# Overlapping the first q projection with the value projection at the start of the second layer's mixer, with a split value evacuation and one more weight ring slot

A Trainium2 kernel in Tile, reviewed for correctness before it was run.

## The reference

~~~python
import jax, jax.numpy as jnp
from jax import lax
import numpy as np
D_MODEL = 1024
BATCH = 1
SEQ = 512
DEPTH = 2
D_MIX = D_MODEL
ATTN_WIDTH = D_MIX // 2
ATTN_HEAD_DIM = 64
ATTN_HEADS = ATTN_WIDTH // ATTN_HEAD_DIM
DILATED_PATTERNS = ((128, 1), (512, 4), (2048, 16))
ROPE_THETA = 10000.0
MLSTM_WIDTH = D_MIX - ATTN_WIDTH
MLSTM_HEADS = 4
MLSTM_HEAD_DIM = MLSTM_WIDTH // MLSTM_HEADS
MLSTM_CHUNK = 128
MLSTM_CONV = 5
PROJ_COLS = 3 * ATTN_WIDTH + 4 * MLSTM_WIDTH + 4 * MLSTM_HEADS
D_FF = ((8 * D_MODEL // 3 + 255) // 256) * 256
FFN_CONV = 3
NORM_EPS = 1e-6
NEG_INF = -1e30
kernel_name = 'hybrid_dilated_attn_mlstm_convffn'
def rms_norm(x, g):
    xf = x.astype(jnp.float32)
    y = xf * lax.rsqrt(jnp.mean(xf * xf, axis=-1, keepdims=True) + NORM_EPS)
    return (y * g.astype(jnp.float32)).astype(x.dtype)
def depthwise_conv_centred(x, w, b):
    k = w.shape[0]
    pad = k // 2
    s = x.shape[1]
    xp = jnp.pad(x, ((0, 0), (pad, pad), (0, 0)))
    out = xp[:, 0:s] * w[0]
    for j in range(1, k):
        out = out + xp[:, j:j + s] * w[j]
    return out + b
def apply_rotary(t):
    s, dh = t.shape[2], t.shape[3]
    inv_freq = ROPE_THETA ** (-jnp.arange(0, dh, 2, dtype=jnp.float32) / dh)
    ang = jnp.arange(s, dtype=jnp.float32)[:, None] * inv_freq[None, :]
    cos, sin = jnp.cos(ang), jnp.sin(ang)
    t1, t2 = t[..., :dh // 2], t[..., dh // 2:]
    return jnp.concatenate([t1 * cos - t2 * sin, t2 * cos + t1 * sin], axis=-1)
def dilated_window_branch(q, k, v, window, dilation):
    b, h, s, dh = q.shape
    half = window // (2 * dilation)
    blk = half
    n_sub = s // dilation
    nb = -(-n_sub // blk)
    lp = nb * blk
    def to_sub(t):
        return jnp.swapaxes(t.reshape(b, h, n_sub, dilation, dh), 2, 3)
    qs = jnp.pad(to_sub(q), ((0, 0), (0, 0), (0, 0), (0, lp - n_sub), (0, 0)))
    kpad = ((0, 0), (0, 0), (0, 0), (blk, lp - n_sub + blk), (0, 0))
    ks = jnp.pad(to_sub(k), kpad)
    vs = jnp.pad(to_sub(v), kpad)
    def band(t):
        return jnp.concatenate(
            [t[:, :, :, i * blk:i * blk + lp].reshape(b, h, dilation, nb, blk, dh) for i in range(3)], axis=4)
    qb = qs.reshape(b, h, dilation, nb, blk, dh)
    kb, vb = band(ks), band(vs)
    scores = jnp.einsum('bhrnqe,bhrnke->bhrnqk', qb, kb) * (dh ** -0.5)
    qi = jnp.arange(nb)[:, None] * blk + jnp.arange(blk)[None, :]
    ki = jnp.arange(nb)[:, None] * blk - blk + jnp.arange(3 * blk)[None, :]
    off = ki[:, None, :] - qi[:, :, None]
    valid = (jnp.abs(off) <= half) & (ki[:, None, :] >= 0) & (ki[:, None, :] < n_sub)
    scores = jnp.where(valid, scores, NEG_INF)
    m = jnp.max(scores, axis=-1, keepdims=True)
    p = jnp.exp(scores - m)
    den = jnp.sum(p, axis=-1)
    out = jnp.einsum('bhrnqk,bhrnke->bhrnqe', p, vb) / den[..., None]
    lse = m[..., 0] + jnp.log(den)
    out = jnp.swapaxes(out.reshape(b, h, dilation, lp, dh)[:, :, :, :n_sub], 2, 3).reshape(b, h, s, dh)
    lse = jnp.swapaxes(lse.reshape(b, h, dilation, lp)[:, :, :, :n_sub], 2, 3).reshape(b, h, s)
    return out, lse
def dilated_attention(q, k, v):
    outs, lses = [], []
    for window, dilation in DILATED_PATTERNS:
        o, l = dilated_window_branch(q, k, v, window, dilation)
        outs.append(o)
        lses.append(l)
    wts = jax.nn.softmax(jnp.stack(lses, axis=0), axis=0)
    out = wts[0][..., None] * outs[0]
    for i in range(1, len(outs)):
        out = out + wts[i][..., None] * outs[i]
    return out
def mlstm_direction(q, k, v, log_i, log_f):
    b, h, s, dh = q.shape
    ch = MLSTM_CHUNK
    nc = s // ch
    k = k * (dh ** -0.5)
    def chunks(t):
        return jnp.moveaxis(t.reshape(b, h, nc, ch, *t.shape[3:]), 2, 0)
    causal = jnp.tril(jnp.ones((ch, ch), dtype=bool))
    def step(carry, xs):
        c_st, n_st, m_st = carry
        qc, kc, vc, lic, lfc = xs
        bcum = jnp.cumsum(lfc, axis=-1)
        dlog = bcum[..., :, None] - bcum[..., None, :] + lic[..., None, :]
        dlog = jnp.where(causal, dlog, NEG_INF)
        inter = bcum + m_st[..., None]
        m_t = jnp.maximum(inter, jnp.max(dlog, axis=-1))
        sc = jnp.einsum('bhte,bhse->bhts', qc, kc) * jnp.exp(dlog - m_t[..., None])
        g = jnp.exp(inter - m_t)
        num = jnp.einsum('bhts,bhsf->bhtf', sc, vc) + g[..., None] * jnp.einsum('bhte,bhef->bhtf', qc, c_st)
        den = jnp.sum(sc, axis=-1) + g * jnp.einsum('bhte,bhe->bht', qc, n_st)
        h_t = num / jnp.maximum(jnp.abs(den), jnp.exp(-m_t))[..., None]
        b_last = bcum[..., -1]
        wlog = b_last[..., None] - bcum + lic
        m_new = jnp.maximum(b_last + m_st, jnp.max(wlog, axis=-1))
        wexp = jnp.exp(wlog - m_new[..., None])
        decay = jnp.exp(b_last + m_st - m_new)
        c_new = decay[..., None, None] * c_st + jnp.einsum('bhs,bhse,bhsf->bhef', wexp, kc, vc)
        n_new = decay[..., None] * n_st + jnp.einsum('bhs,bhse->bhe', wexp, kc)
        return (c_new, n_new, m_new), h_t
    init = (jnp.zeros((b, h, dh, dh), jnp.float32), jnp.zeros((b, h, dh), jnp.float32),
            jnp.zeros((b, h), jnp.float32))
    _, hs = lax.scan(step, init, (chunks(q), chunks(k), chunks(v), chunks(log_i), chunks(log_f)))
    return jnp.moveaxis(hs, 0, 2).reshape(b, h, s, dh)
def hybrid_mixer(hn, w_in, mlstm_conv_w, mlstm_conv_b, mlstm_gate_b, mlstm_head_g, w_out):
    b, s, _ = hn.shape
    f32 = jnp.float32
    sizes = [ATTN_WIDTH] * 3 + [MLSTM_WIDTH] * 4 + [4 * MLSTM_HEADS]
    split_at = np.cumsum(sizes)[:-1].tolist()
    aq, ak, av, mq, mk, mv, mo, gates = jnp.split(hn @ w_in, split_at, axis=-1)
    def heads(t, n):
        return jnp.transpose(t.astype(f32).reshape(b, s, n, -1), (0, 2, 1, 3))
    q = apply_rotary(heads(aq, ATTN_HEADS))
    k = apply_rotary(heads(ak, ATTN_HEADS))
    v = heads(av, ATTN_HEADS)
    attn = dilated_attention(q, k, v)
    attn = jnp.transpose(attn, (0, 2, 1, 3)).reshape(b, s, ATTN_WIDTH).astype(hn.dtype)
    qk = jax.nn.silu(depthwise_conv_centred(jnp.concatenate([mq, mk], axis=-1), mlstm_conv_w, mlstm_conv_b))
    mq, mk = jnp.split(qk, 2, axis=-1)
    q = heads(mq, MLSTM_HEADS)
    k = heads(mk, MLSTM_HEADS)
    v = heads(mv, MLSTM_HEADS)
    g = (gates + mlstm_gate_b).astype(f32).reshape(b, s, 4, MLSTM_HEADS)
    g = jnp.transpose(g, (2, 0, 3, 1))
    h_fwd = mlstm_direction(q, k, v, g[0], jax.nn.log_sigmoid(g[1]))
    flip = lambda t: jnp.flip(t, axis=2)
    h_bwd = flip(mlstm_direction(flip(q), flip(k), flip(v), flip(g[2]), flip(jax.nn.log_sigmoid(g[3]))))
    hm = h_fwd + h_bwd
    hm = hm * lax.rsqrt(jnp.mean(hm * hm, axis=-1, keepdims=True) + NORM_EPS)
    hm = jnp.transpose(hm, (0, 2, 1, 3)).reshape(b, s, MLSTM_WIDTH)
    mlstm = (hm * mlstm_head_g.astype(f32) * jax.nn.sigmoid(mo.astype(f32))).astype(hn.dtype)
    return jnp.concatenate([attn, mlstm], axis=-1) @ w_out
def conv_ffn(hn, w_up, conv_w, conv_b, w_down):
    u = depthwise_conv_centred(hn @ w_up, conv_w, conv_b)
    gate, val = jnp.split(u, 2, axis=-1)
    return (jax.nn.gelu(gate, approximate=True) * val) @ w_down
def setup_inputs(seed: int = 0) -> dict:
    key = jax.random.key(seed)
    ks = jax.random.split(key, 16)
    def nrm(k, shape, scale):
        return jax.random.normal(k, shape, jnp.float32) * scale
    base = jnp.stack([jnp.zeros((MLSTM_HEADS,), jnp.float32),
                      jnp.linspace(3.0, 6.0, MLSTM_HEADS, dtype=jnp.float32)], axis=0)
    gate_b = (nrm(ks[5], (DEPTH, 2, 2, MLSTM_HEADS), 0.1) + base[None, None]).reshape(DEPTH, 4 * MLSTM_HEADS)
    return {
        'x': nrm(ks[0], (BATCH, SEQ, D_MODEL), 1.0),
        'mix_pre_g': 1.0 + nrm(ks[1], (DEPTH, D_MODEL), 0.02),
        'w_in': nrm(ks[2], (DEPTH, D_MODEL, PROJ_COLS), D_MODEL ** -0.5),
        'mlstm_conv_w': nrm(ks[3], (DEPTH, MLSTM_CONV, 2 * MLSTM_WIDTH), MLSTM_CONV ** -0.5),
        'mlstm_conv_b': nrm(ks[4], (DEPTH, 2 * MLSTM_WIDTH), 0.02),
        'mlstm_gate_b': gate_b,
        'mlstm_head_g': 1.0 + nrm(ks[6], (DEPTH, MLSTM_WIDTH), 0.02),
        'w_out': nrm(ks[7], (DEPTH, D_MIX, D_MODEL), D_MIX ** -0.5),
        'mix_post_g': 1.0 + nrm(ks[8], (DEPTH, D_MODEL), 0.02),
        'ffn_pre_g': 1.0 + nrm(ks[9], (DEPTH, D_MODEL), 0.02),
        'w_up': nrm(ks[10], (DEPTH, D_MODEL, 2 * D_FF), D_MODEL ** -0.5),
        'ffn_conv_w': nrm(ks[11], (DEPTH, FFN_CONV, 2 * D_FF), FFN_CONV ** -0.5),
        'ffn_conv_b': nrm(ks[12], (DEPTH, 2 * D_FF), 0.02),
        'w_down': nrm(ks[13], (DEPTH, D_FF, D_MODEL), D_FF ** -0.5),
        'ffn_post_g': 1.0 + nrm(ks[14], (DEPTH, D_MODEL), 0.02),
    }
def reference(x, mix_pre_g, w_in, mlstm_conv_w, mlstm_conv_b, mlstm_gate_b, mlstm_head_g, w_out,
              mix_post_g, ffn_pre_g, w_up, ffn_conv_w, ffn_conv_b, w_down, ffn_post_g):
    for l in range(DEPTH):
        mixed = hybrid_mixer(rms_norm(x, mix_pre_g[l]), w_in[l], mlstm_conv_w[l], mlstm_conv_b[l],
                             mlstm_gate_b[l], mlstm_head_g[l], w_out[l])
        x = x + rms_norm(mixed, mix_post_g[l])
        ff = conv_ffn(rms_norm(x, ffn_pre_g[l]), w_up[l], ffn_conv_w[l], ffn_conv_b[l], w_down[l])
        x = x + rms_norm(ff, ffn_post_g[l])
    return x
_drawn_inputs = setup_inputs
def setup_inputs(seed=0):
    import zlib
    import numpy as np
    out = dict(_drawn_inputs(seed))
    spreads = {}
    factors = {'mlstm_conv_b': 3.234, 'ffn_post_g': 3.52}
    for name, (base, spread) in spreads.items():
        noise = np.random.default_rng([zlib.crc32(name.encode()), seed]).standard_normal(out[name].shape)
        drawn = base * np.exp(spread * noise) if base else spread * noise
        out[name] = __import__('jax').numpy.asarray(drawn.astype(out[name].dtype))
    for name, factor in factors.items():
        out[name] = (out[name] * factor).astype(out[name].dtype)
    return out
~~~

## The kernel before

This version passed the check below.

Parts that the change does not touch are left out, as marked.

~~~python
from collections import deque
from contextlib import ExitStack
import concourse.bass as bass
import concourse.tile as tile
from concourse import mybir
from concourse._compat import with_exitstack
F32 = mybir.dt.float32
F32R = mybir.dt.float32r
I32 = mybir.dt.int32
AF = mybir.ActivationFunctionType
ALU = mybir.AluOpType
AX = mybir.AxisListType
PSUM = bass.MemoryType.PSUM
P = 128
T = 512
D = 1024
KT = D // P
DEPTH = 2
NT = T // P
FF = 2816
FT = FF // P
EPS = 1e-6
RAW = 3
LINE = 256
RING = 3
HD = 128
KSC = HD ** -0.5
SUM1, ROW1, SUM2, ROW2 = [int(t * 2400) for t in (0.6, 3.3, 2, 8)]
RS = -1024.0 / 27.0
C0, C1 = 5.0029696, -3.3363007
ORDER = ["Vqabk", "aqbkV", "qkVab", "qabkV"]
AR = [.55, None, None, .65]
VC = 2 * P + 16
PC = {}
# ... lines 35 to 39 left out
NPC = _o
CC = {}
# ... lines 42 to 46 left out
NCC = _o
NC0 = CC["tri_f"]
NC1 = CC["rowmask"]
class Lines:
    def __init__(self, pool, small, bufs=1):
        self.pool, self.small, self.bufs = pool, small, bufs
    def tile(self, shape, dtype, bufs=None, **kw):
        bufs = bufs or self.bufs
# ... lines 55 to 57 left out
        if n * 4 < LINE:
            return self.small.tile(shape, dtype, bufs=bufs, **kw)
        if n * 4 % LINE == 0:
            return self.pool.tile(shape, dtype, bufs=bufs, **kw)
        flat = self.pool.tile([shape[0], -(-n * 4 // LINE) * LINE // 4], dtype, bufs=bufs, **kw)[:, 0:n]
        if len(shape) == 2:
            return flat
        names = "abcd"[:len(shape) - 1]
        return flat.rearrange(f"p ({' '.join(names)}) -> p {' '.join(names)}", **dict(zip(names, shape[1:-1])))
@with_exitstack
def tile_hybrid_block(ctx: ExitStack, tc: tile.TileContext, xt, w_in, w_v, w_out, w_up, w_down, par, cst, out):
    nc = tc.nc
    pool = lambda name, **kw: ctx.enter_context(tc.tile_pool(name=name, bufs=1, **kw))
    big, small = pool("big"), pool("small")
    big.tile([P, 32], F32, name="fill")
    small.tile([P, 56], F32, name="fill_small")
    const, sm = Lines(big, small), Lines(big, small, 2)
    base = const
    wraw_p, whi_p, wlo_p = Lines(big, small, RAW), Lines(big, small, RING), Lines(big, small, RING)
    pp = pool("pp", space=PSUM)
    def mm_ps():
        return pp.tile([P, T], F32, tag="mm", bufs=3, name="mm")
    turn_ps = [0]
    def mm4_ps():
        turn_ps[0] += 1
        return o_ps() if turn_ps[0] % 4 == 3 else mm_ps()
    def s_ps():
        return pp.tile([P, T], F32, tag="s", bufs=2, name="s")
    def t_ps():
        return pp.tile([P, T], F32, tag="t", bufs=2, name="t")
    def o_ps():
        return pp.tile([P, T], F32, tag="o", bufs=1, name="o")
    f32v = lambda ap: ap.bitcast(F32)
    def lo_part(dst, src, hi):
        nc.vector.tensor_tensor(out=dst, in0=src, in1=f32v(hi), op=ALU.subtract)
    prm = [const.tile([P, NPC], F32, name=f"par{l}") for l in range(DEPTH)]
    xb = [base.tile([P, 2, T], F32, name=f"x{k}") for k in range(KT // 2)]
    x = [xb[k // 2][:, k % 2, :] for k in range(KT)]
    c0 = const.tile([P, NC0], F32, name="c0")
# ... lines 97 to 99 left out
    ones = const.tile([P, P], F32, name="ones")
    nc.gpsimd.memset(ones, 1.0)
    mean = const.tile([P, 1], F32, name="mean")
    nc.gpsimd.memset(mean, 1.0 / D)
    g05 = {}
    def gains(l):
        g05[l] = const.tile([P, 4], F32, name=f"g05_{l}")
# ... lines 107 to 109 left out
    for l in range(DEPTH):
        of = "".join(o.replace("V", "VV") for o in ORDER) + "mmmm"
        for m in range(28):
            if of[m] == "V":
                moving.add(len(plan))
            if m < 2:
                gated.add(len(plan))
                plan.append(w_v[l, m])
            else:
                plan.append(w_in[l, m])
        for m in range(8):
            plan.append(w_out[l, m])
        for m in range(44):
            plan.append(w_up[l, m])
        for m in range(8):
            plan += [w_down[l, m, :, 0:8, :], w_down[l, m, :, 8:16, :], w_down[l, m, :, 16:22, :]]
# ... lines 126 to 128 left out
    def load_raw():
# ... lines 130 to 134 left out
        raw = wraw_p.tile([P, 4 * VC], F32, tag="wraw", name="wraw")
        raw = raw[:, 0:nk * plan[i].shape[2]].rearrange("p (k m) -> p k m", k=nk)
        nc.sync.dma_start(out=raw, in_=plan[i])
        raw_q.append((raw, nk, i))
    def split_w(alloc=None):
        if not raw_q:
# ... lines 141 to 143 left out
        if i in gated:
            hi, lo = (q.tile([P, 4 * VC], F32R, tag=t, name=t).rearrange("p (k c) -> p k c", k=4)
                      for q, t in ((whi_p, "whi"), (wlo_p, "wlo")))
            nc.scalar.copy(out=hi, in_=raw)
            lo_part(lo, raw, hi)
# ... lines 149 to 152 left out
        while k < nk:
            if alloc is None:
                o = 16 if i in moving else 0
                hi, lo = (q.tile([P, 4 * VC], F32R, tag=t, name=t)[:, o:o + 8 * P].rearrange("p (k c) -> p k c", k=8)
                          for q, t in ((whi_p, "whi"), (wlo_p, "wlo")))
            else:
                hi, lo, n = alloc()
# ... lines 160 to 167 left out
        return parts
    def take():
        return ready.popleft() if ready else split_w()
    def prefetch(n):
        while len(ready) < n and raw_q:
            ready.append(split_w())
    due = []
    clock = [0, None]
    def later(rows, fn):
        due.append((clock[0] + rows, fn))
    def settle(all=False):
        due.sort(key=lambda e: e[0])
        while due and (all or due[0][0] <= clock[0]):
            with tc.issue_after(clock[1]):
                due.pop(0)[1]()
    def mac(ps, w, kk, rhs, first, last, cols=None):
        settle()
        clock[0] += 3 * (T if cols is None else cols.stop - cols.start)
        hi, lo = w[kk]
# ... lines 187 to 192 left out
    class Stream:
        def __init__(self, rate):
            self.normal = rate
            self.gens = deque()
            self.due = 0.0
        def start(self, gen, rate=None):
            self.gens.append((gen, rate or self.normal))
        def step(self):
            while self.gens:
                if next(self.gens[0][0], "end") != "end":
                    return True
                self.gens.popleft()
            return False
# ... lines 206 to 215 left out
    def rsqrt(ms, n):
        y = sm.tile([P, n], F32, tag=f"rs_y{n}", name="rs_y")
        a = sm.tile([P, n], F32, tag=f"rs_a{n}", name="rs_a")
# ... lines 219 to 225 left out
    def rsqrt_cols(ms):
        y = sm.tile([P, 2], F32, tag="rs_y2", bufs=4, name="rs_y")
        a = sm.tile([P, 2], F32, tag="rs_a2", name="rs_a")
# ... lines 229 to 240 left out
    HW_ = T // 2
    halves = [slice(0, HW_), slice(HW_, T)]
    class Stats:
        def __init__(self, own, tag):
            self.own, self.tag = own, tag
            self.acc = sm.tile([P, T], F32, tag="acc", name="acc")
            self.sp = [None, None]
            self.late = []
        def add(self, src, n, hf):
# ... lines 250 to 253 left out
            if hf is None:
                sq = sm.tile([P, T], F32, tag="sq", bufs=1, name="sq")
            else:
                tag = self.tag + ("l" if self.tag == "sqq" and n >= KT - self.own else "")
                sq = sm.tile([P, HW_], F32, tag=tag, bufs=2, name=tag)
# ... lines 259 to 278 left out
        def rstd(self, hf):
            ss = sm.tile([P, 2], F32, tag="ss", bufs=4, name="ss")
# ... lines 281 to 284 left out
    def row_of(r, ps):
        for t in range(2):
            nc.tensor.matmul(out=ps[:, t * P:(t + 1) * P], lhsT=r[:, t:t + 1].broadcast_to([P, P]), rhs=ident_rs,
                             start=True, stop=True)
        return ps
    def act_parts(k):
        hi = base.tile([P, T], F32R, tag=f"xh{k}", name="ah")
        lo = base.tile([P, T], F32R, tag=f"xl{k}", name="al")
        return hi, lo
    def pre_operand(g, k, ops, st, hf):
        parts_of(g, k, ops, hf)
        st.add(x[k][:, slice(0, T) if hf is None else halves[hf]], k, hf)
    def parts_of(g, k, ops, hf):
        cols = slice(0, T) if hf is None else halves[hf]
        hi, lo = ops[k][0][:, cols], ops[k][1][:, cols]
        xk = x[k][:, cols]
        nc.scalar.activation(out=hi, in_=xk, func=AF.Copy, scale=g)
        nc.vector.scalar_tensor_tensor(out=lo, in0=xk, scalar=g, in1=f32v(hi), op0=ALU.mult, op1=ALU.subtract)
    class PreScale:
        def __init__(self, st):
            self.st = st
            self.rt = sm.tile([P, NT], F32, tag="rt", name="rt")
            self.row = base.tile([P, T], F32, tag="prow", name="prow")
# ... lines 308 to 312 left out
        def rows(self, hf):
            if self.ps is None:
                self.ps = s_ps()
            row = row_of(self.r[hf], self.ps[:, halves[hf]])
            with tc.high_priority():
                nc.scalar.copy(out=self.row[:, halves[hf]], in_=row)
            nc.vector.tensor_scalar(self.rt[:, 2 * hf:2 * hf + 2], self.r[hf], 1.0 / RS, None, op0=ALU.mult)
        def go(self, hf, then=lambda: None):
            later(SUM2, lambda: self.sums(hf))
            later(ROW2, lambda: (self.rows(hf), then()))
    class Post:
# ... lines 324 to 330 left out
        def put(self, k, src, cols=slice(0, T)):
            c = PC[self.gname] + k
            nc.scalar.activation(out=self.mg[k][:, cols], in_=src, func=AF.Copy, scale=prm[self.l][:, c:c + 1])
        def sums(self, hf):
            self.st.flush(hf)
# ... lines 336 to 339 left out
        def finish(self, hf):
            cols = halves[hf]
            row = row_of(self.r, s_ps()[:, 0:HW_])
            if not self.final and hf == 0:
                self.st2 = Stats(1, "sqq")
            for k in range(KT):
# ... lines 346 to 352 left out
                else:
# ... lines 354 to 356 left out
                    pre_operand(prm[self.nl][:, c:c + 1], k, self.ops, self.st2, hf)
    def first_group(ws, pss, xp, scale, extra=None):
        for hf in range(2):
            cols = halves[hf]
            for k in range(KT):
                if hf == 1 and k == 0:
                    scale.go(0)
                if extra is not None:
                    extra(k, cols)
                for w, ps in zip(ws, pss):
                    mac(ps[:, cols], w, k, xp[k], k == 0, k == KT - 1, cols)
    def last_tiles(ws, kts, act, post, n0, also=None):
        for hf in range(2):
            for i, w in enumerate(ws):
                ps = mm4_ps()
                n = len(kts)
                for j, k in enumerate(kts):
                    if i == len(ws) - 1 and j == n // 2:
                        post.st.flush(hf)
                        if hf == 1 and also is not None:
                            also()
                    mac(ps[:, 0:HW_], w, k, act[k], j == 0, j == n - 1, halves[hf])
                with tc.high_priority():
                    post.st.add(ps[:, 0:HW_], n0 + i, hf)
                    post.put(n0 + i, ps[:, 0:HW_], halves[hf])
            post.go(hf)
        if post.final:
            settle(True)
    def value_macs(out, xk, w, k, cs):
        hi, lo = w
        for c in cs:
            xh, xl = (t[:, c * P:(c + 1) * P] for t in xk)
            settle()
            clock[0] += 3 * hi.shape[-1]
            nc.tensor.matmul(out=out[c], lhsT=xh, rhs=hi, start=(k == 0), stop=False)
            nc.tensor.matmul(out=out[c], lhsT=xh, rhs=lo, start=False, stop=False)
            clock[1] = nc.tensor.matmul(out=out[c], lhsT=xl, rhs=hi, start=False, stop=(k == KT - 1)).ins
    def mixer_first(l, xp, sp, whole=False):
        ws = [take()["all"] for _ in range(2)]
        vps = [mm_ps() if c < 3 else o_ps() for c in range(4)]
        vout = [t[:, 0:VC] for t in vps]
        scale = PreScale(sp() if callable(sp) else sp)
        row = lambda k: [t[:, k % 4, :] for t in ws[k // 4]]
        if whole:
            for k in range(KT):
                if k == 5:
                    scale.go(0)
                    scale.go(1)
                value_macs(vout, xp[k], row(k), k, range(4))
        else:
            for hf in range(2):
                for k in range(KT):
                    if hf == 1 and k == 0:
                        scale.go(0)
                    value_macs(vout, xp[k], row(k), k, (2 * hf, 2 * hf + 1))
            scale.go(1)
        w = take()
        prefetch(RING - 1)
        ps = s_ps()
        for k in range(KT):
            mac(ps, w, k, xp[k], k == 0, k == KT - 1)
        settle(True)
        return vps, [ps], scale
    def mixer(l, xp, first, mp, post):
        pr = prm[l]
        tri = mp.tile([P, 4 * P], F32, tag="p", bufs=2, name="tri")
        nc.sync.dma_start(out=tri, in_=cst[:, NC0:NC1])
        tb = mp.tile([P, NCC - NC1], F32, name="tb")
        nc.sync.dma_start(out=tb, in_=cst[:, NC1:NCC])
        cc = lambda n, w=128: tb[:, CC[n] - NC1:CC[n] - NC1 + w]
        tris = {n: tri[:, i * P:(i + 1) * P] for i, n in enumerate(("tri_f", "tri_b", "mask_f", "mask_b"))}
        cosr, sinr, biasT, rowmask = cc("cos", T), cc("sin", T), cc("bias", 896), cc("rowmask", 8)
        tri01 = mp.tile([P, 2, P], F32, name="tri01")
        nc.vector.tensor_copy(out=tri01, in_=tri[:, 0:2 * P].rearrange("p (d t) -> p d t", d=2))
        bdm = mp.tile([P, 4, P], F32R, tag="bdm", name="bdm")
        nc.vector.tensor_copy(out=bdm[64:128], in_=cc("ind", 4)[64:128].unsqueeze(2).broadcast_to([64, 4, P]))
        uu = mp.tile([P, P], F32R, name="uu")
        nc.vector.tensor_copy(out=uu[0:64, :], in_=ones[0:64, :])
        st = {}
        cat = {}
        vps, pss, scale = first
        st["rt"], st["row"] = scale.rt, scale.row
        def gates(vps):
            G = mp.tile([P, 4, 16], F32, name="G")
            V = nc.vector
            for c in range(4):
                V.scalar_tensor_tensor(out=G[:, c, :], in0=vps[c][:, 2 * P:VC], scalar=st["rt"][:, c:c + 1],
                                       in1=pr[:, PC["gb"]:PC["gb"] + 16], op0=ALU.mult, op1=ALU.add)
            n32 = lambda nm: mp.tile([P, 2, 4, 4], F32, name=nm)
# ... lines 446 to 452 left out
            nc.scalar.activation(out=e, in_=fg, func=AF.Abs)
            nc.scalar.activation(out=e, in_=e, func=AF.Exp, scale=-1.0)
            V.tensor_scalar(z, e, 2.0, None, op0=ALU.add)
            V.reciprocal(out=z, in_=z)
# ... lines 457 to 467 left out
            fl = lf.rearrange("p d j h -> p (d j h)")
            nc.tensor.matmul(out=bp[:, 0:16], lhsT=tris["tri_f"], rhs=fl[:, 0:16], start=True, stop=True)
            nc.tensor.matmul(out=bp[:, 16:32], lhsT=tris["tri_b"], rhs=fl[:, 16:32], start=True, stop=True)
            nc.tensor.matmul(out=bp[:, 32:64], lhsT=ones, rhs=fl, start=True, stop=True)
            bb = mp.tile([P, 64], F32, name="bb")
            V.tensor_copy(out=bb, in_=bp[:, 0:64])
# ... lines 474 to 476 left out
            U = mp.tile([P, 2, 16], F32, name="U")
# ... lines 478 to 480 left out
            ut = mp.tile([P, P], F32, name="ut")
            V.tensor_copy(out=ut[0:32, :], in_=up[0:32, 0:P])
            V.tensor_copy(out=ut[64:96, :], in_=up[0:32, 0:P])
            cm = mp.tile([32, P], F32, name="cm")
            cb = mp.tile([32, P], F32, tag="gm", name="cb")
# ... lines 486 to 489 left out
            cl = mp.tile([32, 1], F32, name="cl")
# ... lines 491 to 494 left out
            dgm = mp.tile([32, 32], F32, name="dgm")
            V.tensor_scalar(dgm, ident[0:32, 0:32], cl, None, op0=ALU.mult)
            yield
            cp = t_ps()
            nc.tensor.matmul(out=cp[:, 0:32], lhsT=ones[0:32, :], rhs=dgm, start=True, stop=True)
            nc.tensor.transpose(cp[:, 32:64], cm, ident[0:32, 0:32])
            cml = cp[:, 0:32].rearrange("p (d n) -> p d n", d=2)
            cmt = cp[:, 32:64].rearrange("p (d n) -> p d n", d=2)
            mv = mp.tile([P, 2, 16], F32, name="mprev")
            nc.gpsimd.memset(mv, 0.0)
            ml = mp.tile([P, 2, 16], F32, name="mlast")
# ... lines 506 to 511 left out
            ex = mp.tile([P, 3, 2, 16], F32, name="ex")
# ... lines 513 to 521 left out
            mpr = mp.tile([32, 1], F32, name="mpr")
            dj = mp.tile([32, 32], F32, name="dj")
            V.tensor_tensor(out=dj, in0=ident[0:32, 0:32], in1=mv[0:32].rearrange("p d n -> p (d n)"), op=ALU.mult)
            V.tensor_reduce(out=mpr, in_=dj, axis=AX.X, op=ALU.add)
            nm = mp.tile([32, P], F32, name="nm")
            V.tensor_scalar(nm, cm, mpr, -1.0, op0=ALU.max, op1=ALU.mult)
            gm = mp.tile([32, P], F32, tag="gm", name="gm")
            V.tensor_scalar(gm, nm, mpr, None, op0=ALU.add)
            bdg = mp.tile([P, 4, P], F32R, tag="bdg", name="bdg")
            nc.gpsimd.memset(f32v(bdg[64:128]), 0.0)
            for bd, src, place in ((bdm, nm, "Q0"), (bdg, gm, "Q1")):
                full = mp.tile([32, 4, P], F32, tag=place, name="bdfull")
# ... lines 534 to 540 left out
            lo_part(uu[96:128, :], ut[64:96, :], uu[64:96, :])
            st["uu"] = uu
            yield
        def conv_out(ps, i, name):
            u = mp.tile([P, T], F32, tag="cu", bufs=2, name="cu")
            nc.vector.tensor_tensor(out=u, in0=ps, in1=st["row"], op=ALU.mult)
            w = lambda j: pr[:, PC["mcw"] + j * 8 + i:PC["mcw"] + j * 8 + i + 1]
            a = mp.tile([P, T], F32, tag="ca", bufs=2, name="ca")
            nc.scalar.activation(out=a, in_=u, func=AF.Identity, scale=w(2), bias=pr[:, PC["mcb"] + i:PC["mcb"] + i + 1])
            for j in (0, 1, 3, 4):
                s = j - 2
                o_, i_ = (slice(-s, T), slice(0, T + s)) if s < 0 else (slice(0, T - s), slice(s, T))
                nc.vector.scalar_tensor_tensor(out=a[:, o_], in0=u[:, i_], scalar=w(j), in1=a[:, o_],
                                               op0=ALU.mult, op1=ALU.add)
            nc.scalar.activation(out=u, in_=a, func=AF.Tanh, scale=0.5)
            r = mp.tile([P, T], F32, tag=name, name=name)
            nc.vector.scalar_tensor_tensor(out=r, in0=u, scalar=1.0, in1=a, op0=ALU.add, op1=ALU.mult)
            st[name] = r
        def v_out(pss):
            v1 = mp.tile([P, 4, P + 1], F32, tag="v1", name="v1")
            nc.vector.memset(v1[:, :, P:P + 1], 1.0)
            f = mp.tile([P, 4, P], F32, tag="vt", name="vf")
            vs = mp.tile([P, 4, 2, 2, 64], F32R, tag="vs", name="vs")
            if len(pss) == 4:
                for c, ps in enumerate(pss):
                    r = st["rt"][:, c:c + 1]
                    nc.scalar.activation(out=v1[:, c, 0:P], in_=ps[:, 0:P], func=AF.Copy, scale=r)
                    nc.vector.tensor_scalar(f[:, c], ps[:, P:2 * P], r, None, op0=ALU.mult)
            for b, ps in enumerate(pss if len(pss) == 2 else ()):
                cb = slice(2 * b, 2 * b + 2)
                v = ps.rearrange("p (c i f) -> p c i f", c=2, i=2)
                rt = st["rt"][:, cb].unsqueeze(2).broadcast_to([P, 2, P])
                nc.vector.tensor_tensor(out=v1[:, cb, 0:P], in0=v[:, :, 0], in1=rt, op=ALU.mult)
                nc.vector.tensor_tensor(out=f[:, cb], in0=v[:, :, 1], in1=rt, op=ALU.mult)
            fv = f.rearrange("p c (a e) -> p c a e", a=2)
            nc.scalar.copy(out=vs[:, :, :, 0, :], in_=fv)
            lo_part(vs[:, :, :, 1, :], fv, vs[:, :, :, 0, :])
            st["v1"], st["av"] = v1, vs
        def mo_out(ps, h):
            sg = mp.tile([P, T], F32, tag="cu", bufs=2, name="sg")
            nc.vector.tensor_tensor(out=sg, in0=ps, in1=st["row"], op=ALU.mult)
            nc.scalar.activation(out=sg, in_=sg, func=AF.Tanh, scale=0.5)
            nc.vector.tensor_scalar(sg, sg, 1.0, g05[l][:, h:h + 1], op0=ALU.add, op1=ALU.mult)
            nc.vector.tensor_tensor(out=cat[4 + h], in0=cat[4 + h], in1=sg, op=ALU.mult)
        def rot_out(ps, name):
            a = mp.tile([P, T], F32, tag="ca", bufs=2, name="ra")
            b = mp.tile([P, T], F32, tag="cu", bufs=2, name="rb")
            for q in range(4):
                o_ = 32 * (q ^ 1)
                nc.scalar.copy(out=b[32 * q:32 * q + 32, :], in_=ps[o_:o_ + 32, :])
            nc.vector.tensor_tensor(out=a, in0=ps, in1=cosr, op=ALU.mult)
            nc.vector.tensor_tensor(out=b, in0=b, in1=sinr, op=ALU.mult)
            nc.vector.tensor_tensor(out=a, in0=a, in1=b, op=ALU.add)
            A_, B_ = slice(0, 64), slice(64, 128)
            t = [mp.tile([P, T], F32R, tag=name + i, name=name + i) for i in "01"]
# ... lines 596 to 607 left out
        klo = [mp.tile([P, T], F32R, name=f"klo{i}") for i in range(2)]
        nc.gpsimd.memset(f32v(klo[0][64:128]), 0.0)
        nc.gpsimd.memset(f32v(klo[1][0:64]), 0.0)
        def new_cat(k):
            cat[k] = mp.tile([P, T], F32, tag=f"cat{k}", name=f"cat{k}")
            return cat[k]
        def attn(hp):
            qs2, (kh, kl) = st["aq"], st["ak"]
            ct = new_cat(hp)
            def scores(a, qt):
                qs = slice(qt * P, (qt + 1) * P)
                s = s_ps()
                nc.tensor.matmul(out=s, lhsT=qs2[a][:, qs], rhs=kh[a], start=True, stop=False)
                nc.tensor.matmul(out=s, lhsT=qs2[a][:, qs], rhs=kl[a], start=False, stop=True)
                p_ = mp.tile([P, T], F32, tag="p", bufs=2, name="p")
                mx = sm.tile([P, 1], F32, tag="mx", bufs=4, name="mx")
                o_ = 384 - qt * P
                nc.vector.tensor_tensor_reduce(out=p_, in0=s, in1=biasT[:, o_:o_ + T], scale=-0.125, scalar=3e38,
                                               op0=ALU.add, op1=ALU.min, accum_out=mx)
                den = sm.tile([P, 1], F32, tag="den", bufs=4, name="den")
                nc.scalar.activation(out=p_, in_=p_, func=AF.Exp, scale=-1.0, bias=mx, accum_out=den)
                nc.vector.reciprocal(out=den, in_=den)
                nc.scalar.activation(out=p_, in_=p_, func=AF.Copy, scale=den)
                return p_
            def turn(p_, pt, qi):
# ... lines 633 to 642 left out
            for n, (a, qt) in enumerate(units):
# ... lines 644 to 647 left out
                if qt % 2 == 0:
                    pt = (mp.tile([P, 4, 2 * P], F32R, tag="pth", bufs=2, name="pth"),
                          mp.tile([P, 4, 2 * P], F32R, tag="ptl", bufs=2, name="ptl"))
                turn(cur, pt, qt % 2)
                yield
                if qt % 2 == 1:
                    if qt == 1:
                        o = o_ps()
                    ov = o[:, (qt - 1) * P:(qt + 1) * P]
                    vs = st["av"]
                    for i in range(2):
                        for kk in range(4):
                            nc.tensor.matmul(out=ov, lhsT=vs[:, kk, a].rearrange("p i e -> p (i e)"), rhs=pt[i][:, kk, :],
                                             start=(i == 0 and kk == 0), stop=(i == 1 and kk == 3))
                    if qt == 3:
# ... lines 663 to 666 left out
        def mlstm(h):
            q2, k2, v1 = st["mq"], st["mk"], st["v1"]
            em = st["em"].rearrange("p d n -> p (d n)")
            we, de = st["we"], st["de"]
# ... lines 671 to 675 left out
            for d in range(2):
                t = mp.tile([P, 3, P], F32, tag=f"kw{d}", name=f"kw{d}")
                wcol = we[:, d, h:h + 9:4]
                src = tv[:, 0:3, :] if d == 0 else tv[:, 3:0:-1, :]
                nc.vector.tensor_tensor(out=t, in0=src, in1=wcol.unsqueeze(2).broadcast_to([P, 3, P]), op=ALU.mult)
                kw.append(t)
            yield
            cs = []
            for d in range(2):
                dp = o_ps() if d == 0 else t_ps()
                dv = dp[:, 0:387].rearrange("p (j f) -> p j f", j=3)
                for j in range(3):
                    c = j if d == 0 else 3 - j
                    nc.tensor.matmul(out=dv[:, j, :], lhsT=kw[d][:, j, :], rhs=v1[:, c, :], start=True, stop=True)
                t = mp.tile([P, 3, P + 1], F32, tag=f"cs{d}", name=f"cs{d}")
                nc.scalar.copy(out=t[:, 0, :], in_=dv[:, 0, :])
                for j in (1, 2):
                    nc.vector.scalar_tensor_tensor(out=t[:, j, :], in0=t[:, j - 1, :], scalar=de[:, d, 4 * j + h:4 * j + h + 1],
                                                   in1=dv[:, j, :], op0=ALU.mult, op1=ALU.add)
                cs.append(t)
                yield
            sp_ = s_ps()
            for c in range(4):
                s_ = slice(c * P, (c + 1) * P)
                nc.tensor.matmul(out=sp_[:, s_], lhsT=k2[:, s_], rhs=q2[:, s_], start=True, stop=True)
            sm_ = (mp.tile([P, T], F32, name="scf"), mp.tile([P, T], F32, tag="sc", name="scb"))
            for d in range(2):
# ... lines 703 to 706 left out
            W, Q = [], []
            for d in range(2):
                rm = rowmask[:, d * 4 + h:d * 4 + h + 1]
                lu = mp.tile([P, P], F32R, tag="lu", bufs=2, name="lu")
                nc.vector.tensor_scalar(lu, f32v(st["uu"][:, :]), rm, None, op0=ALU.mult)
                ep = s_ps()
                nc.tensor.matmul(out=ep, lhsT=lu, rhs=st["bdm"].rearrange("p c t -> p (c t)"), start=True, stop=True)
                t = mp.tile([P, T], F32, tag=f"W{d}", name=f"W{d}")
                nc.scalar.activation(out=t, in_=ep, func=AF.Exp)
                nc.vector.scalar_tensor_tensor(out=t, in0=t, scalar=3e38, in1=sm_[d], op0=ALU.min, op1=ALU.mult)
                W.append(t)
                yield
                gp_ = s_ps()
                nc.tensor.matmul(out=gp_, lhsT=lu, rhs=st["bdg"].rearrange("p c t -> p (c t)"), start=True, stop=True)
                t = mp.tile([P, T], F32, tag=f"Q{d}", name=f"Q{d}")
                nc.scalar.activation(out=t, in_=gp_, func=AF.Exp)
                nc.vector.scalar_tensor_tensor(out=t, in0=t, scalar=0.5, in1=q2, op0=ALU.mult, op1=ALU.mult)
                Q.append(t)
                yield
            hs = mp.tile([P, 4, P], F32, tag="sc", name="hs")
            ssq = sm.tile([P, 4], F32, tag="ssq", name="ssq")
            for c in range(4):
                s_ = slice(c * P, (c + 1) * P)
                nd = s_ps()
                nv = nd[:, 0:258].rearrange("p (d f) -> p d f", d=2)
                for d in range(2):
                    j = c if d == 0 else 3 - c
                    nc.tensor.matmul(out=nv[:, d, :], lhsT=W[d][:, s_], rhs=v1[:, c, :], start=True, stop=(j == 0))
                    if j:
                        nc.tensor.matmul(out=nv[:, d, :], lhsT=Q[d][:, s_], rhs=cs[d][:, j - 1, :], start=False, stop=True)
                r2 = sm.tile([P, 2], F32, tag="r2", bufs=4, name="r2")
                e2 = em[:, 4 * c + h:29 - 4 * c + h:28 - 8 * c]
                dn = nv[:, :, P]
                nc.vector.tensor_tensor(out=r2, in0=dn, in1=e2, op=ALU.max)
                nc.vector.scalar_tensor_tensor(out=r2, in0=dn, scalar=-1.0, in1=r2, op0=ALU.mult, op1=ALU.max)
                nc.vector.reciprocal(out=r2, in_=r2)
                nc.scalar.activation(out=hs[:, c, :], in_=nv[:, 0, 0:P], func=AF.Copy, scale=r2[:, 0:1])
                nc.vector.scalar_tensor_tensor(out=hs[:, c, :], in0=nv[:, 1, 0:P], scalar=r2[:, 1:2], in1=hs[:, c, :],
                                               op0=ALU.mult, op1=ALU.add)
                jk = mp.tile([P, P], F32, tag="jk", name="jk")
                nc.scalar.activation(out=jk, in_=hs[:, c, :], func=AF.Square, accum_out=ssq[:, c:c + 1])
                yield
            nc.vector.tensor_scalar(ssq, ssq, 1.0 / HD, EPS, op0=ALU.mult, op1=ALU.add)
            r = rsqrt(ssq[:, :], 4)
            nc.vector.tensor_tensor(out=hs, in0=hs, in1=r[:, :].unsqueeze(2).broadcast_to([P, 4, P]), op=ALU.mult)
            yield
            tp = t_ps()
            for c in range(4):
                nc.tensor.transpose(tp[:, c * P:(c + 1) * P], hs[:, c, :], ident)
            nc.scalar.copy(out=new_cat(4 + h), in_=tp)
            yield
        chain = gates(vps)
        next(chain)
        v_out(vps)
        for t in (cosr, sinr):
            nc.vector.tensor_tensor(out=t, in0=t, in1=st["row"], op=ALU.mult)
        prefetch(RING - 1)
        A = Stream(.5)
        M = Stream(.36)
        def proj():
            if pss:
                return pss.pop(0)
            w = take()
            prefetch(RING - 1)
            ps = mm_ps()
            for k in range(KT):
                mac(ps, w, k, xp[k], k == 0, k == KT - 1)
                M.pump()
                A.pump()
            return ps
        def proj_v():
            ws = [take()["all"] for _ in range(2)]
            prefetch(1)
            vps = []
            for c in range(4):
                if c % 2 == 0:
                    vps.append(mm_ps())
                o_ = vps[-1][:, (c % 2) * 2 * P:(c % 2 + 1) * 2 * P]
                for k in range(KT):
                    w = [w[:, 2 * (k % 4):2 * (k % 4) + 2, :].rearrange("p i f -> p (i f)") for w in ws[k // 4]]
                    value_macs({c: o_}, xp[k], w, k, (c,))
                    if k % 2:
                        M.pump()
                        A.pump()
            return vps
        M.start(chain, .6)
        for r in range(4):
            done = set()
            for c in ORDER[r]:
                if c == "V" and r == 0:
                    pass
                elif c == "V":
                    vps = proj_v()
                    M.run()
                    A.run()
                    v_out(vps)
                elif c in "qk":
                    conv_out(proj(), r + 4 * (c == "k"), "m" + c)
# ... lines 805 to 821 left out
        cp = {}
        cat_tags = {0: ("mq", "mk"), 1: ("W0", "Q0"), 2: ("W1", "Q1"), 4: ("bdm", "bdg"), 5: ("ca", "ca"), 6: ("v1", "sc"),
                    7: ("cu", "cu"), 3: ("aq0", "aq1")}
        def cat_parts(k):
            hi, lo = (mp.tile([P, T], F32R, tag=t, bufs=2 if t in ("ca", "cu") else 1, name="cp") for t in cat_tags[k])
# ... lines 827 to 832 left out
        def new_mg(m):
            post.mg[m] = mp.tile([P, T], F32, tag=f"cat{m}", name=f"mg{m}")
# ... lines 835 to 839 left out
        G = 3
        ws = [take() for _ in range(G)]
        pss = [mm_ps() for _ in range(G)]
        spare = [("kw0", "cs0", 3, 1), ("kw1", "cs1", 3, 1), ("lu", "ut", 1, 2), ("lu", "uu", 1, 2)]
        def spare_place():
            *tags, n, bufs = spare.pop(0)
            ts = []
            for t in tags:
                w = P + 1 if t[0] == "c" else P
                ts.append(mp.tile([P, n * w], F32R, tag=t, bufs=1 if t[0] == "u" else bufs, name="wsp").rearrange("p (n m) -> p n m", n=n)[:, :, 0:P])
            return ts + [n]
        for n, k in enumerate(order[:7]):
            for w, ps in zip(ws, pss):
                mac(ps, w, k, cp[k], n == 0, False)
            A.run(2)
            if n == 2:
                ready.append(split_w(spare_place))
        A.run()
        cat_parts(order[7])
        for m in range(G):
            mac(pss[m], ws[m], order[7], cp[order[7]], False, True)
        prefetch(RING)
        for m in range(G):
            wo_done(m, pss[m])
        def late_place():
            return (mp.tile([P, 8, P], F32R, tag="pth", bufs=2, name="pth"),
                    mp.tile([P, 8, P], F32R, tag="ptl", bufs=2, name="ptl"), 8)
        ws = [split_w(late_place) for _ in range(2)]
        for m in range(G, KT - 2):
            w = take()
            ps = o_ps() if m == G else mm_ps()
            prefetch(RING if m == G else RING - 1)
            for n, k in enumerate(order):
                mac(ps, w, k, cp[k], n == 0, n == KT - 1)
            wo_done(m, ps)
        prefetch(RING)
        turn = [0]
        def next_place():
            turn[0] += 1
            if turn[0] == 1:
                t = mp.tile([P, NCC - NC1], F32R, tag="tb", name="wnx")
                return [t[:, i * 7 * P:(i + 1) * 7 * P].rearrange("p (k m) -> p k m", k=7) for i in range(2)] + [7]
            if turn[0] == 2:
                return [mp.tile([P, P], F32R, tag="lu", bufs=2, name="wnx").rearrange("p (k m) -> p k m", k=1) for _ in range(2)] + [1]
            tags = ("p", "p") if turn[0] == 3 else ("ak0", "ak1")
            return [mp.tile([P, 4, P], F32R, tag=t, bufs=2 if t == "p" else 1, name="wnx") for t in tags] + [4]
# ... lines 886 to 890 left out
    FG = 4
# ... lines 892 to 898 left out
    def ffn(l, xp, first, fp, post):
# ... lines 900 to 902 left out
        def conv_out(ps, m, tag):
            u = fp.tile([P, T], F32, tag="u", bufs=2, name="u")
            nc.vector.tensor_tensor(out=u, in0=ps, in1=st["row"], op=ALU.mult)
            w = lambda j: pr[:, PC["fcw"] + j * 44 + m:PC["fcw"] + j * 44 + m + 1]
            a = fp.tile([P, T], F32, tag=tag, bufs=2 if tag == "cg" else 1, name=tag)
# ... lines 908 to 913 left out
        def unit(i, pg, pv):
# ... lines 915 to 918 left out
            hi = fp.tile([P, T], F32R, name=f"hh{i}")
            lo = fp.tile([P, T], F32R, name=f"hl{i}")
# ... lines 921 to 939 left out
        for m in range(KT):
            pl = base if fg_tags[m] == "prow" else fp
            post.mg[m] = pl.tile([P, T], F32, tag=fg_tags[m], bufs=nb.get(fg_tags[m], 1), name=f"fg{m}")
        slots = [0, 1, 2, 3, 6, 7]
        def late_place():
            k = slots.pop(0)
            return (base.tile([P, 4, P], F32R, tag=f"xh{k}", name="wlh"), base.tile([P, 4, P], F32R, tag=f"xl{k}", name="wll"), 4)
# ... lines 947 to 967 left out
        def next_place():
            k = places.pop(0)
            return (fp.tile([P, 4, P], F32R, tag=f"hh{k}", name="wnx"), fp.tile([P, 4, P], F32R, tag=f"hl{k}", name="wnx"), 4)
# ... lines 971 to 995 left out
    ident_rs = const.tile([P, P], F32, name="ident_rs")
# ... lines 997 to 1000 left out
    for l in range(DEPTH):
        with tc.tile_pool(name=f"mix{l}", bufs=1) as mb, tc.tile_pool(name=f"mixs{l}", bufs=1) as ms:
# ... lines 1003 to 1009 left out
        with tc.tile_pool(name=f"ffn{l}", bufs=1) as fb:
# ... lines 1011 to 1051 left out
def kernel(**inputs):
# ... lines 1053 to 1088 left out
    for name, v in (("xt", xt), ("w_in", w_in), ("w_v", w_v), ("w_out", w_out), ("w_up", w_up), ("w_down", w_down),
# ... lines 1090 to 1092 left out
        args.append(nc.dram_tensor(f"in_{name}", v.shape, mybir.dt.from_np(v.dtype), kind="ExternalInput").ap())
    args.append(nc.dram_tensor("out_0_dram", (P, KT, T), F32, kind="ExternalOutput").ap())
# ... lines 1095 to 1100 left out
~~~

## The change

In the second layer the first mLSTM q projection now runs half by half inside the value projection loop, so the tensor engine has more work while the second half of x is still being normalised. The wait for the remaining row scales moves into the mixer, where the next projection covers it and the first two value chunks are evacuated early. The whi and wlo rings grow by one slot, because two value weights and the q weight are now held together.

~~~diff
--- before.py
+++ after.py
@@ -72,9 +72,9 @@
     big.tile([P, 32], F32, name="fill")
     small.tile([P, 56], F32, name="fill_small")
     const, sm = Lines(big, small), Lines(big, small, 2)
     base = const
-    wraw_p, whi_p, wlo_p = Lines(big, small, RAW), Lines(big, small, RING), Lines(big, small, RING)
+    wraw_p, whi_p, wlo_p = Lines(big, small, RAW), Lines(big, small, RING + 1), Lines(big, small, RING + 1)
     pp = pool("pp", space=PSUM)
     def mm_ps():
         return pp.tile([P, T], F32, tag="mm", bufs=3, name="mm")
     turn_ps = [0]
@@ -403,14 +403,18 @@
                     scale.go(0)
                     scale.go(1)
                 value_macs(vout, xp[k], row(k), k, range(4))
         else:
+            wq, q = take(), s_ps()
             for hf in range(2):
                 for k in range(KT):
                     if hf == 1 and k == 0:
                         scale.go(0)
                     value_macs(vout, xp[k], row(k), k, (2 * hf, 2 * hf + 1))
+                    mac(q[:, halves[hf]], wq, k, xp[k], k == 0, k == KT - 1, halves[hf])
             scale.go(1)
+            prefetch(RING - 1)
+            return vps, [q], scale
         w = take()
         prefetch(RING - 1)
         ps = s_ps()
         for k in range(KT):
@@ -555,15 +559,19 @@
             nc.scalar.activation(out=u, in_=a, func=AF.Tanh, scale=0.5)
             r = mp.tile([P, T], F32, tag=name, name=name)
             nc.vector.scalar_tensor_tensor(out=r, in0=u, scalar=1.0, in1=a, op0=ALU.add, op1=ALU.mult)
             st[name] = r
-        def v_out(pss):
-            v1 = mp.tile([P, 4, P + 1], F32, tag="v1", name="v1")
-            nc.vector.memset(v1[:, :, P:P + 1], 1.0)
-            f = mp.tile([P, 4, P], F32, tag="vt", name="vf")
-            vs = mp.tile([P, 4, 2, 2, 64], F32R, tag="vs", name="vs")
+        def v_out(pss, cs=(0, 1, 2, 3)):
+            if "half" in st:
+                v1, f = st.pop("half")
+                cs = (2, 3)
+            else:
+                v1 = mp.tile([P, 4, P + 1], F32, tag="v1", name="v1")
+                nc.vector.memset(v1[:, :, P:P + 1], 1.0)
+                f = mp.tile([P, 4, P], F32, tag="vt", name="vf")
             if len(pss) == 4:
-                for c, ps in enumerate(pss):
+                for c in cs:
+                    ps = pss[c]
                     r = st["rt"][:, c:c + 1]
                     nc.scalar.activation(out=v1[:, c, 0:P], in_=ps[:, 0:P], func=AF.Copy, scale=r)
                     nc.vector.tensor_scalar(f[:, c], ps[:, P:2 * P], r, None, op0=ALU.mult)
             for b, ps in enumerate(pss if len(pss) == 2 else ()):
@@ -571,8 +579,12 @@
                 v = ps.rearrange("p (c i f) -> p c i f", c=2, i=2)
                 rt = st["rt"][:, cb].unsqueeze(2).broadcast_to([P, 2, P])
                 nc.vector.tensor_tensor(out=v1[:, cb, 0:P], in0=v[:, :, 0], in1=rt, op=ALU.mult)
                 nc.vector.tensor_tensor(out=f[:, cb], in0=v[:, :, 1], in1=rt, op=ALU.mult)
+            if cs == (0, 1):
+                st["half"] = (v1, f)
+                return
+            vs = mp.tile([P, 4, 2, 2, 64], F32R, tag="vs", name="vs")
             fv = f.rearrange("p c (a e) -> p c a e", a=2)
             nc.scalar.copy(out=vs[:, :, :, 0, :], in_=fv)
             lo_part(vs[:, :, :, 1, :], fv, vs[:, :, :, 0, :])
             st["v1"], st["av"] = v1, vs
@@ -754,8 +766,16 @@
             for c in range(4):
                 nc.tensor.transpose(tp[:, c * P:(c + 1) * P], hs[:, c, :], ident)
             nc.scalar.copy(out=new_cat(4 + h), in_=tp)
             yield
+        if due:
+            v_out(vps, (0, 1))
+            w = take()
+            ps = mm_ps()
+            for k in range(KT):
+                mac(ps, w, k, xp[k], k == 0, k == KT - 1)
+            pss.append(ps)
+            settle(True)
         chain = gates(vps)
         next(chain)
         v_out(vps)
         for t in (cosr, sinr):
~~~

## The check

The check is the build for the chip, then a run in the instruction-level simulator with its race detector on. The run must end, and the outputs must be finite and agree with the reference within bounds. The ways it can end:

A. it passes
B. a data race: two accesses to the same memory (SBUF, PSUM or DRAM) that nothing orders, a PSUM bank conflict among them
C. a semaphore race: a wait that different increments can meet, or an increment or clear that is not ordered with a wait and can change what the wait sees
D. deadlock or hang: instructions wait on each other for ever, whether the build finds the cycle, the simulator stops, or the run times out
E. NaN or inf turns up in an output or on the way
F. wrong values: finite, but they differ from the reference by more than the check allows
G. a read of memory that was never written or still holds another tile's data, or an access out of bounds
H. the build refuses the kernel: no space, an operand or instruction that the hardware rules do not allow, or a check of the builder such as low-precision accumulation
I. the chip stops the program with an error

## The review, before the run

In `mixer_first`, only the `whole=False` path changes. The `whole` path still ends in `settle(True)`, so `due` is empty and `if due:` is skipped.

**Deferred work against its reader (least trusted).** `v_out(vps, (0, 1))` reads `st["rt"][:, c:c + 1]` for c = 0 and 1. Those columns are written only by `rows(0)`, queued by `later(ROW2, ...)` in `scale.go(0)`. A queued function is traced only when `settle()` runs, as at the head of `mac` or `value_macs`, and, unless it is `settle(True)`, only if its due count is `<= clock[0]`.

Counts:
- `value_macs` adds 3·272 = 816 per chunk. With two chunks that is 1632 per k.
- The new half-width `mac` adds 3·256 = 768. One k costs 2400 and one half costs 19200.
- `ROW2` is int(8·2400) = 19200.
- With the loop starting at c0, `go(0)` runs at c0+19200, so `rows(0)` is due at c0+38400.
- The last `settle()` in the loop is in the k = 7 `mac`, at c0+38400−768 = c0+37632. `rows(0)` is not yet due.
- The loop ends at exactly c0+38400, but nothing settles after that. `scale.go(1)` and `prefetch(RING - 1)` follow, then the return. The old `settle(True)` is gone from this path.

The shown part of `mixer` before `if due:` has only DMAs, copies, memsets and tile calls. The early `v_out` is therefore traced before any write to this `rt` tile. `rows(0)` comes only with the first `mac` after it.

Tile orders accesses by trace order, so it sees a read with no producer. The tile has no slot yet, and the tag's two slots were used by earlier `PreScale` objects. Only a `settle()` in the omitted driver lines would rescue this, and the old code needed none there.

**PSUM `mm` slots.** `vps` holds three `mm` slots and `o`. The new `ps = mm_ps()` needs `vps[0]` released, but `gates` still has to read its columns 256:272. That read needs only `rt[:, 0:1]` from `rows(0)`, not `rows(1)`. Provided dependencies follow overlapping regions, it can be scheduled while the tensor engine waits. There is no cycle, but the margin is thin.

**PSUM `s` slots.** q holds one of two until `conv_out`. `Post.finish(1)` and then `scale.ps` use the other in turn. Safe.

**Accumulation groups in q.** The second half's `start` falls in the same bank as the first half. The Trainium skill's PSUM page says the first matmul of a group clears the written bits of the whole bank but not the data. Half 0 is complete by then, so it is safe. The value chunks are in other banks.

**Weight ring.** Two V weights, q and one prefetched weight make four, which matches `RING + 1`. A fifth split is traced after the V loop, so its slot can come free.

**Order of projections.** `pss` becomes [q, a]. `ORDER[0]` is "Vqabk", so the pops match.

**Split `v_out`.** The first call stores `half`. The second pops it, does chunks 2 and 3, and builds `vs`. Later `proj_v` calls find no `half`. Safe.

**SBUF.** The rings add 2·4352 = 8704 bytes per partition. Counting visible tiles gives about 216 KB before and 225 KB after. The earlier version already seems to exceed the usual 208 KiB budget and fits, so the limit here is probably the full 224 KiB. Some doubt remains.

**Numerics.** The products and scales are unchanged if `rt` is valid.

The likely failure is the scale column being read before it is written. It could instead surface as a builder refusal or as a slot that is never given.

Chances: A 12%, B 2%, C 1%, D 11%, E 4%, F 3%, G 57%, H 9%, I 1%.

Forecast: G.

## The result

The version read memory that it had not written, or went out of bounds.

~~~text
RuntimeError: Attempt to read data for sbuf tensor rt_6300 (id: 980) accessed memory that's potentially conflicting with
  - rt_179 (line 59, id: 55)
~~~

## The repair

A later version passed the same check. Against the failing version:

~~~diff
--- before.py
+++ after.py
@@ -405,18 +405,19 @@
                 value_macs(vout, xp[k], row(k), k, range(4))
         else:
             wq, q = take(), s_ps()
             for hf in range(2):
                 for k in range(KT):
                     if hf == 1 and k == 0:
                         scale.go(0)
                     value_macs(vout, xp[k], row(k), k, (2 * hf, 2 * hf + 1))
                     mac(q[:, halves[hf]], wq, k, xp[k], k == 0, k == KT - 1, halves[hf])
+            settle(True)
             scale.go(1)
             prefetch(RING - 1)
             return vps, [q], scale
         w = take()
         prefetch(RING - 1)
         ps = s_ps()
         for k in range(KT):
             mac(ps, w, k, xp[k], k == 0, k == KT - 1)
         settle(True)
~~~

## Why

**The fault.** The changed branch of `mixer_first` returns while the function that writes `rt` columns 0 and 1 is still waiting in `due`. `mixer` then reads those columns at once, through `v_out(vps, (0, 1))`.

The only write shown to those columns is in `PreScale.rows`: `nc.vector.tensor_scalar(self.rt[:, 2 * hf:2 * hf + 2], ...)`. With hf = 0 it is queued by `later(ROW2, lambda: (self.rows(hf), then()))` and emitted only when `settle` finds its count reached or is called as `settle(True)`. `settle` runs before the clock is advanced, in both `mac` and `value_macs`.

Let c0 be the clock when the loop starts.

- One k adds 2 · 3 · 272 = 1632 for the two value chunks, then 3 · 256 = 768 for the half-width q `mac`. That is 2400 in all.
- `scale.go(0)` runs after eight k's, at c0 + 19200. `SUM2` is 4800, so `sums(0)` is due at c0 + 24000 and runs inside the loop. `ROW2` is 19200, so `rows(0)` is due at c0 + 38400.
- The last `settle` in the loop opens the final `mac`, at c0 + 36000 + 1632 = c0 + 37632. `rows(0)` is still 768 short.
- That `mac` moves the clock to c0 + 38400, but no `settle` follows it in the branch.

The earlier version ended this path with a full-width projection and `settle(True)`. The change returns before reaching either.

In `mixer`, `if due:` is true and `v_out(vps, (0, 1))` takes `r = st["rt"][:, c:c + 1]` as the scale of its ScalarE and VectorE instructions. `rows(0)` is emitted only by the first `mac` after it. In trace order the read precedes every shown write of this tile.

`rt` is 16 bytes per partition and comes from `sm`, which has two buffers. `rt_6300` and `rt_179` carry the same tile name. The message fits a reader of the later tile reaching bytes that still belong to the earlier one.

**The repair.** Its one added line is `settle(True)`, between the loop and `scale.go(1)`. It emits everything still queued, `rows(0)` included, before the return. The early `v_out` now has a traced producer for columns 0 and 1, and an ordinary dependency orders the two.

The position matters. Standing before `scale.go(1)`, the line leaves the second half's work queued. `due` is therefore still non-empty and the early evacuation still happens. Columns 2 and 3 come from the existing `settle(True)` after the new projection. That call is needed, because the projection adds only 8 · 1536 = 12288 against 19200.

This cures the fault, since the write now precedes the read, and the checker is not bypassed. The repair has no unrelated lines. The extra ring slot, the split `v_out` and the half-width q groups are unchanged and pass with it.

By the count, a plain `settle()` at the same place would also emit `rows(0)`, because 38400 has then been reached exactly. That is not run.

**Not settled.** The message does not say which of the early `v_out`'s reads was refused first, nor which `PreScale` owned `rt_179`. The count assumes that queued functions do not advance the clock; some of their lines are left out.

## On a chip

By the code, yes: nothing would make the read wait for a write traced after it, so value chunks 0 and 1 would be scaled by whatever the slot held, probably an earlier `PreScale`'s factors, giving finite but wrong numbers and no error. This rests on the code and the tool message; no run on a chip is shown.

## The review in hindsight

The review named the fault, and the letter matches. The deciding step was to compare the last `settle()` with the due count: "in the k = 7 `mac`, at c0+38400−768 = c0+37632. `rows(0)` is not yet due." A check of the final clock value alone would have given 38400 and looked safe. What settled it was noticing that `settle` runs before the clock moves.

It also predicted that "the tag's two slots were used by earlier `PreScale` objects", which fits the two `rt` names in the message. It rightly left open a `settle()` in the omitted driver lines.

The doubts on `mm` slots and SBUF space were kept as chances for D and H. The repaired version passes with those lines unchanged, which closes them.

## What to carry to other kernels

When emission is deferred by a counter, a value exists only from the point where its function is emitted. If a change removes a flush or moves a reader earlier, compare the due count with the counter at the last flush before the reader, and note whether the flush runs before or after the counter is advanced. Tile orders a read only after writes already traced, so a read traced ahead of its tile's first write has no producer and can land on an earlier tile of the same tag.
